# A change to a kernel

A Trainium2 kernel in raw Bass. Each change is traced through the code before it is run; then its result is given, and at the end why.

## The inputs

From the reference program:

~~~python
D_MODEL = 2048
BATCH = 1
SEQ = 512
DEPTH = 1
DEC_BATCH = 8
DEC_SEQ = 8
PAST_LEN = 2048
PAGE_SIZE = 128
D_CONV = D_MODEL // 2
CONV_GROUPS = 8
CONV_W = 31
HEAD_DIM = 128
N_HEADS = (D_MODEL // 2) // HEAD_DIM
N_KV_HEADS = 2
D_ATTN = N_HEADS * HEAD_DIM
D_MIX = D_CONV + D_ATTN
KV_W = N_KV_HEADS * HEAD_DIM
N_IDX_HEADS = 16
IDX_DIM = 64
TOPK_MAX = 256
Q_BLOCK = 128
ROPE_THETA = 10000.0
D_FF = 5632
FFN_CONV_W = 3
EPS = 1e-6
IN_SIZES = [D_CONV, D_CONV, D_ATTN, KV_W, KV_W, N_IDX_HEADS * IDX_DIM, IDX_DIM, N_IDX_HEADS]
IN_SPLITS = [sum(IN_SIZES[:i + 1]) for i in range(len(IN_SIZES) - 1)]
N_IN = sum(IN_SIZES)
kernel_name = 'hymba_conformer_dsa_convffn_step'
_drawn_inputs = setup_inputs
def setup_inputs(seed: int = 0) -> dict:
    key = jax.random.key(seed)
    ks = jax.random.split(key, 32)
    f32 = jnp.float32
    nrm = lambda k, shp, s: jax.random.normal(k, shp, f32) * s
    n_pages = PAST_LEN // PAGE_SIZE
    n_used = DEC_BATCH * n_pages
    n_pool = n_used + max(1, n_used // 4)
    page_table = jax.random.permutation(ks[0], n_pool)[:n_used].reshape(DEC_BATCH, n_pages).astype(jnp.int32)
    D = D_MODEL
    return {
        'x_prompt': nrm(ks[1], (BATCH, SEQ, D), 1.0),
        'x_sample': nrm(ks[2], (DEC_BATCH, DEC_SEQ, D), 1.0),
        'cache_k': nrm(ks[3], (DEPTH, n_pool, PAGE_SIZE, N_KV_HEADS, HEAD_DIM), 1.0),
        'cache_v': nrm(ks[4], (DEPTH, n_pool, PAGE_SIZE, N_KV_HEADS, HEAD_DIM), 1.0),
        'cache_kidx': nrm(ks[5], (DEPTH, n_pool, PAGE_SIZE, IDX_DIM), 1.0),
        'state_conv': nrm(ks[6], (DEPTH, DEC_BATCH, CONV_W - 1, D_CONV), 0.5),
        'state_ffn': nrm(ks[7], (DEPTH, DEC_BATCH, FFN_CONV_W - 1, 2 * D_FF), 1.0),
        'page_table': page_table,
        'c_prompt': nrm(ks[8], (BATCH, D), 1.0),
        'c_sample': nrm(ks[9], (DEC_BATCH, D), 1.0),
        'norm1': 1.0 + nrm(ks[10], (DEPTH, D), 0.02),
        'w_ada': nrm(ks[11], (DEPTH, D, 6 * D), 0.5 * D ** -0.5),
        'b_ada': nrm(ks[12], (DEPTH, 6 * D), 0.02),
        'w_in': nrm(ks[13], (DEPTH, D, N_IN), D ** -0.5),
        'g_q': 1.0 + nrm(ks[14], (DEPTH, HEAD_DIM), 0.02),
        'g_k': 1.0 + nrm(ks[15], (DEPTH, HEAD_DIM), 0.02),
        'w_dw_a': nrm(ks[16], (DEPTH, CONV_W, D_CONV), CONV_W ** -0.5),
        'b_dw_a': nrm(ks[17], (DEPTH, D_CONV), 0.02),
        'gn_g': 1.0 + nrm(ks[18], (DEPTH, D_CONV), 0.02),
        'gn_b': nrm(ks[19], (DEPTH, D_CONV), 0.02),
        'g_o': 1.0 + nrm(ks[20], (DEPTH, HEAD_DIM), 0.02),
        'w_out': nrm(ks[21], (DEPTH, D_MIX, D), D_MIX ** -0.5),
        'norm2': 1.0 + nrm(ks[22], (DEPTH, D), 0.02),
        'w_up': nrm(ks[23], (DEPTH, D, 2 * D_FF), D ** -0.5),
        'w_dw_f': nrm(ks[24], (DEPTH, FFN_CONV_W, 2 * D_FF), FFN_CONV_W ** -0.5),
        'b_dw_f': nrm(ks[25], (DEPTH, 2 * D_FF), 0.02),
        'w_down': nrm(ks[26], (DEPTH, D_FF, D), D_FF ** -0.5),
    }
def setup_inputs(seed=0):
    import zlib
    import numpy as np
    out = dict(_drawn_inputs(seed))
    spreads = {}
    factors = {'g_q': 8.0,
     'g_k': 2.809,
     'b_dw_a': 8.0,
     'gn_g': 38.73,
     'gn_b': 37.044,
     'g_o': 27.162,
     'norm2': 7.809,
     'b_dw_f': 8.0}
    for name, (base, spread) in spreads.items():
        noise = np.random.default_rng([zlib.crc32(name.encode()), seed]).standard_normal(out[name].shape)
        drawn = base * np.exp(spread * noise) if base else spread * noise
        out[name] = __import__('jax').numpy.asarray(drawn.astype(out[name].dtype))
    for name, factor in factors.items():
        out[name] = (out[name] * factor).astype(out[name].dtype)
    return out
~~~

## The kernel

This version passes the check below. Parts that the changes do not touch are left out, as marked.

~~~python
import numpy as np
import concourse.bass as bass
from concourse import mybir
from contextlib import ExitStack
F32 = mybir.dt.float32
F32R = mybir.dt.float32r
BF16 = mybir.dt.bfloat16
I32 = mybir.dt.int32
ACT = mybir.ActivationFunctionType
ALU = mybir.AluOpType
AX = mybir.AxisListType
D, SEQ, DB, DS = 2048, 512, 8, 8
NS = DB * DS
T = SEQ + NS
# ... lines 15 to 20 left out
NIH, IDXD = 16, 64
DFF = 5632
FT = DFF // 128
CW = 31
NC = 9
EPS = 1e-6
C_ZA, C_ZG, C_Q, C_K, C_V, C_QI, C_KI = 0, 1024, 2048, 3072, 3328, 3584, 4608
NIN = 4688
NEW = PAST + DS
# ... lines 30 to 36 stand in the diff
U_ADA = 0
U_IDX = U_ADA + 8 * 8
U_MIX = U_IDX + 9 * 2
U_QKV = U_MIX + 8 * 12
U_ADB = U_QKV + 12 * 2
# ... lines 42 to 44 left out
def const_table():
    cols, parts, at = {}, [], 0
# ... lines 47 to 85 left out
    add("ident", np.eye(128, dtype=np.float32))
    rep = np.zeros((NS, DB, 8, 8), np.float32)
    for b in range(DB):
# ... lines 89 to 91 left out
    pos = np.concatenate([np.arange(SEQ), np.tile(PAST + np.arange(DS), DB)]).astype(np.float32)
# ... lines 93 to 98 left out
class Tally:
    def __init__(self, base, i=0, per=0):
        self.base, self.i, self.per = base, i, per
        self.whole = ADA1 if base < U_QKV else ADA1 + ADA2 if base < U_ADB else ADA1 + ADA2 + ADA3
        self.mix = U_MIX <= base < U_QKV
        self.ring = base + (2 if base >= U_QKV else 0)
    def slot(self, k, n):
        assert self.per % n == 0
        if self.mix:
            return k % 2 if k < 4 else 2 + k % 2
        return (self.ring + k) % n
    def turn(self, k, n):
        if self.mix:
            s = self.slot(k, n)
            before = (U_MIX + 3 - s) // 4
            return before + (2 * self.i + k // 2 if k < 4 else 4 * self.i + (k - 4) // 2)
        late = (-8 if (self.ring + k) % n < 2 else 7) if self.base >= U_QKV else 0
        return (self.ring + k) // n + self.i * (self.per // n) + late
    def index(self, k):
        assert not self.mix or k < 4
        return self.base - self.whole + k + self.i * (self.per - 8 if self.mix else self.per)
class Chain:
    def __init__(self, eng, sem):
        self.eng, self.sem, self.n, self.sym, self.held = eng, sem, 0, 0, 0
# ... lines 123 to 125 left out
    def __call__(self, ins):
        self.raise_(ins)
        self.eng.wait_ge(self.sem, self.n + self.sym)
# ... lines 129 to 131 left out
    def catch(self):
        self.eng.wait_ge(self.sem, self.held + self.sym)
    def enter(self, i, start, per):
        self.start_n, self.per = self.n, per
# ... lines 136 to 140 left out
def layer_program(nc, x_prompt, x_sample, cache_k, cache_v, cache_kidx, state_conv, state_ffn, page_table,
# ... lines 142 to 144 left out
    V, A, G = nc.vector, nc.scalar, nc.gpsimd
    mm, tr = nc.tensor.matmul, nc.tensor.transpose
    ctx = ExitStack()
    with ctx:
        def sb(name, shape, dt=F32):
            return ctx.enter_context(nc.sbuf_tensor(name, shape, dt))
        def at(offset, name, shape, dt=F32):
            with ExitStack() as inner:
                if offset:
                    inner.enter_context(nc.sbuf_tensor(f"below_{name}", [128, offset // 4], F32))
                return inner.enter_context(nc.sbuf_tensor(name, shape, dt))
        def sem(name):
            return ctx.enter_context(nc.semaphore(name))
        ident_t = sb("ident", [128, 128])
        ident = ident_t[:, :]
# ... lines 160 to 185 left out
        ptab = sb("ptab", [1, DB * PAGES], I32)
        Osb = tmp[:, :, :].rearrange("p a b -> p (a b)")[:, 0:1024]
        TB = T * 4
        XB = KT * TB
# ... lines 190 to 196 left out
        o_sc = o_tab + 2 * TB
        scP = at(o_sc, "scP", [128, 3, 512])
# ... lines 199 to 202 left out
        cN = at(5 * D * 4 + 4096, "cN", [NC, D])
        rep32 = at(5 * D * 4 + 4096 + D * 4, "rep32", [NS, 512])
        xT = at(o_w, "xT", [128, KT, T])
        qiT = at(o_w, "qiT", [128, 8, T])
        o = o_w + 8 * TB
# ... lines 208 to 214 stand in the diff
        qiD = at(o + 18944 + TB, "qiD", [128, DB, NIH, DS])
        convT = at(o_w, "convT", [128, 8, T])
        hist = at(o, "hist", [128, CW - 1 + SEQ])
        hs = at(o + 2176, "hs", [128, DB, CW - 1 + DS])
        sg = at(o + 3456, "sg", [128, T])
        yb = at(o + 3456 + TB, "yb", [128, 2, T])
        ye = at(o + 3456 + 3 * TB, "ye", [128, SEQ])
        o_st = o + 3456 + 3 * TB + 4 * SEQ
        stN = at(o_st, "stN", [120, 2, 128])
        cvs = at(o_st + 1024, "cvs", [NS, 2, 128])
        prod = at(o_st + 2048, "prod", [128, DB, DS, CW])
        yc = at(o_st + 2048 + 4 * NS * CW, "yc", [128, T])
        qT = at(o, "qT", [128, 8, T])
        kT = at(o + 8 * TB, "kT", [128, 2, T])
        vNat = at(o + 10 * TB, "vNat", [128, 5, 256])
        vv = at(o + 10 * TB + 5120, "vv", [128, 2, T])
# ... lines 231 to 240 left out
        qD = at(o_tab + PADK * 4 + 8192, "qD", [128, DB, NH, DS])
# ... lines 242 to 245 left out
        gL = at(o_c + (GT + 1) * TB, "gL", [128, GT + 1, T], F32R)
        o_f = o_x + KT * TB
        up = at(o_f, "up", [128, 2, 2 + SEQ])
        us = at(o_f + 4128, "us", [128, 2, DB, 2 + DS])
        sF = at(o_f + 4800, "sF", [128, FT * 2, 2 * DB])
        uS = at(o_f + 10432, "uS", [128, 2, 2 * GT, 2 * DB])
# ... lines 252 to 257 left out
        ps_all = ctx.enter_context(nc.psum_tensor("ps", [128, 8, 512], F32))
        def bank(n, rows=128, c0=0, c1=512):
            return ps_all[0:rows, n, c0:c1]
        def pair(n, rows=128):
            return ps_all[0:rows, n:n + 2, 0:TH]
# ... lines 263 to 291 left out
        s_kd = [sem(f"s_kd{n}") for n in range(KID)]
        s_qsw = sem("s_qsw")
        s_kw, s_kwv, s_kit, s_kie, s_kio = [sem(n) for n in ("s_kw", "s_kwv", "s_kit", "s_kie", "s_kio")]
        s_is, s_ir, s_ia = sem("s_is"), sem("s_ir"), sem("s_ia")
        s_dt, s_de, s_ds, s_dr, s_da = [sem(n) for n in ("s_dt", "s_de", "s_ds", "s_dr", "s_da")]
# ... lines 297 to 326 left out
        def by8(ap):
            return ap.rearrange("p (b t) -> p b t", t=DS)
        def w(eng, s, v):
            if not isinstance(v, int) or v > 0:
                eng.wait_ge(s, v)
        def rows(ap, tiles):
            return ap.rearrange("(k p) n -> p k n", k=tiles)
        def turns(eng, start, end, body, chain=None, per=0):
            body(start)
            if end - start > 1:
                with eng.Fori(start + 1, end) as i:
                    if chain:
                        chain.enter(i, start + 1, per)
                    body(i)
                if chain:
                    chain.leave(end - start - 1)
        def pages_of(eng, dst, cache, b, p0, n, s):
            for k in range(n):
# ... lines 345 to 353 stand in the diff
                sp.wait_ge(s_lo, n + 1)
            def multiplied(n):
                sp.wait_ge(s_au, n + 1)
            def weight(u, k, src, width):
                sp.dma_start(raw[:, u.slot(k, 4), :].rearrange("p (k n) -> p k n", n=width), src)\
                    .then_inc(s_raw[u.slot(k, 4)], 16)
            def chunk(u, k, mat, col, width=128, before=None):
                for h in range(2):
                    if before:
                        before(h)
                    else:
                        taken(u.index(k + h) - 4)
                    s = u.slot(k + h, 4)
                    sp.dma_start(raw[:, s, 0:8 * width].rearrange("p (k n) -> p k n", n=width),
                                 rows(mat[h * 1024:h * 1024 + 1024, bass.ds(col, width)], 8)).then_inc(s_raw[s], 16)
            def ada(u, k, nb, before):
                for m in range(8):
                    before(m)
                    weight(u, k + m, rows(w_ada[0, m * 256:m * 256 + 256, bass.ds(nb * 512, 512)], 2), 512)
            win, wout, wup, wdn = w_in[0], w_out[0], w_up[0], w_down[0]
            sp.dma_start(cN[0:1, :], c_prompt).then_inc(s_c, 16)
            sp.dma_start(cN[1:NC, :], c_sample).then_inc(s_c, 16)
            ada(Tally(U_ADA), 0, 4, lambda m: multiplied(m - 4) if m >= 4 else None)
            with sp.Fori(1, 4) as i:
                ada(Tally(U_ADA, i, 8), 0, i + 4, lambda m: multiplied(i * 8 + m - 4))
            with sp.Fori(4, 8) as i:
                ada(Tally(U_ADA, i, 8), 0, i - 4, lambda m: multiplied(i * 8 + m - 4))
            for c in range(2):
                chunk(Tally(U_IDX), 2 * c, win, C_QI + 128 * c, before=lambda h: multiplied(ADA1 - 4 + 2 * c + h))
            with sp.Fori(1, 4) as i:
                for c in range(2):
                    chunk(Tally(U_IDX, i, 4), 2 * c, win, i * 256 + (C_QI + 128 * c))
            chunk(Tally(U_IDX), 16, win, C_KI, 80)
            sp.wait_ge(s_pt, 16)
            sp.wait_ge(s_X, KT)
            for n in range(0, KID, 2):
# ... lines 390 to 398 left out
            for n in range(KID, 32, 2):
                kid_load(sp, n)
            def half(u, k, h, mat, col):
                s = u.slot(k, 4)
                sp.dma_start(raw[:, s, :].rearrange("p (k n) -> p k n", n=128),
                             rows(mat[h * 1024:h * 1024 + 1024, col:col + 128], 8)).then_inc(s_raw[s], 16)
            def ada_part(u, k, m, nb):
                weight(u, k, rows(w_ada[0, m * 256:m * 256 + 256, nb * 512:nb * 512 + 512], 2), 512)
            def mix_weight(n):
                i, q = n // 4, n % 4
                u = Tally(U_MIX, i, 12)
                taken(u.index(q) - 2)
                half(u, q, q % 2, win, i * 128 + (C_ZG, C_ZA)[q // 2])
            def mix_ada(n):
                i, q = n // 4, n % 4
                u = Tally(U_MIX, i, 12)
                for m in (2 * q, 2 * q + 1):
                    if n:
                        multiplied(ADA1 + 8 * i + m - 2)
                    else:
                        taken(u.index(0) - 4 + m)
                    ada_part(u, 4 + m, m, i + 8)
            w(sp, s_scD, 1)
            mix_weight(0)
            mix_weight(1)
            mix_ada(0)
# ... lines 425 to 430 stand in the diff
                    sp.dma_start(stN[:, :, :], state_conv[0].rearrange("b r c -> (b r) c")[:, i * 128:i * 128 + 128]
                                 .rearrange("(h p) c -> p h c", h=2)).then_inc(s_stn, 16)
                mix_ada(n)
            nat = [(nk_p, nk_s, 0), (nk_p, nk_s, 1), (nv_p, nv_s, 0), (nv_p, nv_s, 1)]
            def kv_out(n):
                dp, ds_, g = nat[n]
                sp.wait_ge(s_ve, n + 1)
                src_p = stage[:, :] if n < 2 else vNat[:, 0:4, g * 128:g * 128 + 128]
                src_s = kS[:, :] if n < 2 else vNat[0:NS, 4, g * 128:g * 128 + 128]
                if n < 2:
                    src_p = src_p.rearrange("p (n d) -> p n d", d=HD)
                sp.dma_start(dp[0, 0, :, g, :].rearrange("(n p) d -> p n d", p=128), src_p).then_inc(s_vo, 16)
# ... lines 443 to 451 stand in the diff
                    kv_out(c - 3)
            for n in range(2, 4):
                kv_out(n)
            def k_pages(n):
                w(sp, s_ktt, 2 * (n - 3))
                if n == 2:
                    sp.wait_ge(s_oe, 4)
                pages_of(sp, lambda k: k_slot(n)[:, k, :], cache_k, n // 4, n % 4 * 4, 4, s_kp[n % 4])
            for n in range(8):
                ada(Tally(U_ADB + 8 * n), 0, 16 + n, lambda m: taken(Tally(U_OUT).index(m) - 4) if n == 0 and m < 4
                    else multiplied(ADA1 + ADA2 + 8 * n + m - 4))
                if n == 0:
                    sp.wait_ge(s_used, Tally(U_OUT).index(0) + 2)
                if n in (1, 2):
                    k_pages(n - 1)
            for n in range(2, 4 * DB):
                k_pages(n)
            sp.wait_ge(s_doe, DB)
            for n in range(5):
                w(sp, s_x2t, 4 * (n - 1))
                src = x_prompt[0, n * 128:n * 128 + 128, :] if n < 4 else x_sample.rearrange("b t d -> (b t) d")
                sp.dma_start(xN2[0:128 if n < 4 else NS, n % 2, :], src).then_inc(s_x2[n % 2], 16)
            for c in range(2):
                chunk(Tally(U_OUT), 2 * c, wout, 128 * c, before=lambda h: multiplied(ADA1 + ADA2 + ADA3 - 4 + 2 * c + h))
            with sp.Fori(1, 8) as i:
                for c in range(2):
                    chunk(Tally(U_OUT, i, 4), 2 * c, wout, i * 256 + 128 * c)
            def up_units(u, k, g, j, rows_of=None):
                for v in range(2):
                    def before(h):
                        taken(u.index(k + 2 * v + h) - 4)
                        if rows_of is not None and h + v == 0:
                            rows_ready(rows_of)
                    chunk(u, k + 2 * v, wup, g * (GT * 128) + (v * DFF + j * 128), before=before)
            def down_unit(u, k, g, m):
                taken(u.index(k) - 4)
# ... lines 488 to 532 left out
        def _(pool):
            G.memset(ones[:, :], 1.0).then_inc(s_ready, 1)
            G.memset(csT[:, :, NC:], 0.0).then_inc(s_ready, 1)
            def lo(u, k, n, width=1024):
                for m in range(k, k + n):
                    pool.wait_ge(s_hi, u.index(m) + 1)
# ... lines 539 to 557 left out
            lo(Tally(U_QKV), 0, 4)
            conv_rows(7)
            with pool.Fori(1, 6) as i:
                lo(Tally(U_QKV, i, 4), 0, 4)
            pool.wait_ge(s_used, Tally(U_OUT).index(0) + 2)
            for b in range(DB):
                w(pool, s_dv, b - 1)
                pages_of(pool, lambda k: Vp[:, b % 2, k, :], cache_v, b, 0, PAGES, s_vp[b % 2])
# ... lines 566 to 572 left out
        def _(act):
            act.dma_start(cst[:, :], consts[:, 0:n_small]).then_inc(s_cst, 16)
            a = cols["ident"][0]
            act.dma_start(ident, consts[:, a:a + 128]).then_inc(s_cst, 16)
# ... lines 577 to 580 left out
            for r, src, n in vec:
                act.dma_start(vN[r:r + n, 0, :], src.rearrange("(r c) -> r c", c=128)).then_inc(s_vec, 16)
# ... lines 583 to 590 left out
            for n in range(5):
                src = x_prompt[0, n * 128:n * 128 + 128, :] if n < 4 else x_sample.rearrange("b t d -> (b t) d")
                act.dma_start(xN[0:128 if n < 4 else NS, n, :], src).then_inc(s_x[n], 16)
# ... lines 594 to 599 left out
            def hi(u, k, n=1, width=1024):
                for m in range(k, k + n):
                    act.wait_ge(s_raw[u.slot(m, 4)], (u.turn(m, 4) + 1) * 16)
                    act.wait_ge(s_used, u.index(m) + 1)
# ... lines 604 to 641 left out
                operand_hi(0, 4 * n + 2, 4 * n + 4)
            hi(Tally(U_IDX), 2, 2)
            with act.Fori(1, 4) as i:
                hi(Tally(U_IDX, i, 4), 0, 4)
            hi(Tally(U_IDX), 16, 2, 640)
# ... lines 647 to 660 stand in the diff
                A.activation(row, row, ACT.Silu, scale=vT[:, 0, bass.ds(i + GN_G, 1)], bias=vT[:, 0, bass.ds(i + GN_B, 1)])\
                    .then_inc(s_cv, 1)
            def squares(i):
                act.wait_ge(s_mu, i + 1)
                A.activation(sq[:, 0, 0:SEQ], bank(6), ACT.Square)
# ... lines 666 to 680 left out
            def state_in(i):
                act.wait_ge(s_stt, i + 1)
                w(act, s_ps, 3 * (i - 1) + 1)
                A.activation(hs[:, :, 0:CW - 1], bank(5, 128, 0, 240).rearrange("p (b r) -> p b r", b=DB), ACT.Copy).then_inc(s_ste, 1)
            def mix(i):
# ... lines 686 to 701 left out
                act.wait_ge(s_used, u.index(1) + 3)
# ... lines 703 to 706 left out
                else:
                    hi(Tally(U_QKV), 0)
# ... lines 709 to 718 left out
            u = Tally(U_QKV)
# ... lines 720 to 741 left out
            for u in range(34):
# ... lines 743 to 750 left out
                S = (u // 8 + 1) * 128
                act.wait_ge(s_mx, u + 1)
                w(act, s_pt_, u - 1)
                A.activation(Pm[:, u % 2, 0:S], bank(u % 2, 128, 0, S), ACT.Exp, bias=small[:, 0, u % 8:u % 8 + 1],
                             accum_out=small[:, 1 + 6 * (u // 8 % 2), u % 8:u % 8 + 1]).then_inc(s_ex, 1)
            for b in range(DB + 1):
                if b < DB:
                    l = 5 * (b % 2)
                    act.wait_ge(s_dm, b + 1)
                    A.activation(Pd[:, 0:PAST], ps_all[0:NS, 4:8, :], ACT.Exp, bias=small[0:NS, 4, 0:1],
# ... lines 761 to 767 left out
            act.wait_ge(s_doe, DB)
            for k in range(KT):
                src = convT[:, k, :] if k < 8 else qT[:, k - 8, :]
                A.activation(XH[:, k, :], src, ACT.Copy).then_inc(s_mh, 1)
# ... lines 772 to 780 left out
            for half in range(2):
                act.wait_ge(s_snt, half + 1)
                if half == 0:
                    A.activation(sF[:, :, :].rearrange("p (h i) r -> p i h r", i=SN_T)[:, 0:8],
                                 ps_all[:, 4:6, :].rearrange("p a (i h r) -> p (a i) h r", h=8, r=16), ACT.Copy).then_inc(s_sne, 1)
# ... lines 786 to 794 left out
            def up_evac(u, k, g, j, v):
                e = 8 * g + 2 * j + v
                ch = g * GT + (j + v * FT)
                act.wait_ge(s_used, u.index(k) + 3)
# ... lines 799 to 810 left out
                A.activation(by8(tmp[:, v, SEQ:T]), us[:, v, :, 0:DS], ACT.Identity, bias=bias, scale=tap).then_inc(s_t0, 1)
# ... lines 812 to 885 left out
        def _(pe):
            pe.sem_inc(s_used, 2)
            def unit(u, m, dst, k0, first, last, width=128, kts=8, k_from=0, nn=0, stride=None, opH=None, opL=None, inc=True,
# ... lines 889 to 891 left out
                for k in range(k_from, kts):
# ... lines 893 to 896 left out
                    for wt, x in ((h, opH), (h, opL), (l, opH)):
                        for t in range(2):
                            st = first and k == 0 and wt is h and x is opH
                            sp_ = last and k == kts - 1 and wt is l
                            ins = mm(dst[:, t, :], wt, x(k0 + k, t), start=st, stop=sp_)
# ... lines 902 to 906 left out
            def gemm(u, k, slot, rows_=128, operand_from=None, quarter=None, middle=None, last_quarter=None):
                for m in range(2):
                    pe.wait_ge(s_lo, u.index(k + m) + 1)
# ... lines 910 to 923 left out
            def ada_unit(u, k, m, bk=4):
                s = u.slot(k + m, 4)
                pe.wait_ge(s_raw[s], (u.turn(k + m, 4) + 1) * 16)
                for kt in (2 * m, 2 * m + 1):
                    g = 32 * (kt % 4)
                    ins = mm(ps_all[g:g + 32, bk, :], csT[:, kt, :], raw[:, s, kt % 2 * 512:kt % 2 * 512 + 512],
                             start=kt < 4, stop=kt >= KT - 4)
                ins.then_inc(s_au, 1)
            def ada_sum(nth, bk=5):
                pe.wait_ge(s_adr, nth + 1)
                w(pe, s_ade, nth)
                for j in range(4):
                    ins = mm(bank(bk, 128, j * NC, j * NC + NC), adr[:, j * 128:j * 128 + 128], cc("fold"),
# ... lines 937 to 940 left out
            for k in range(KT):
                ins = tr(bank(6, 128, k * NC, k * NC + NC), cN[:, k * 128:k * 128 + 128], ident[0:NC, 0:NC])
# ... lines 943 to 945 left out
            for n, r in enumerate(vrows):
                if n == 4:
                    pe.wait_ge(s_cTe, 1)
                ins = tr(bank(7 if n < 4 else 6, 128, n % 4 * 128, n % 4 * 128 + r), vN[0:r, n, :], ident[0:r, 0:r])
# ... lines 950 to 953 left out
            for n in range(20):
# ... lines 955 to 960 left out
                for j in range(4):
                    c = (4 * q + j) * 128
                    ins = tr(bank(n % 4, 128, j * 128, j * 128 + r), xN[0:r, tt, c:c + 128], ident[0:r, 0:r])
                ins.then_inc(s_xt, 1)
            def sums(between):
                for k in range(KT):
# ... lines 967 to 969 left out
                    for t in range(2):
                        ins = mm(bank(6 + t, 128, 0, TH), ones[:, :], sq[:, k % 2, t * TH:t * TH + TH],
# ... lines 972 to 978 left out
            def rot64(c):
                pe.wait_ge(s_tmp, c + 1)
                w(pe, s_rope, c)
                for t in range(2):
                    ins = mm(bank(6 + t, 128, 0, TH), cc("rot64"), tmp[:, c % 2, t * TH:t * TH + TH], start=True, stop=True)
# ... lines 984 to 987 left out
            with pe.Fori(1, 4) as i:
                for c in range(2):
# ... lines 990 to 993 left out
                    for t in range(2):
                        ins = mm(bank(6 + t, 128, 0, TH), cc("rot64"), tmp[:, 1 - c, t * TH:t * TH + TH],
# ... lines 996 to 1001 left out
            for n in range(4):
                mm(bank(2, 128, n * 16, n * 16 + 16), tmp[0:80, 0, n * 128:n * 128 + 128], cc("selw", 80), start=True, stop=True)
            ins = mm(bank(2, 128, 64, 128), cc("expw", 80), tmp[0:80, 0, SEQ:T], start=True, stop=True)
            ins.then_inc(s_kw, 1)
            pe.wait_ge(s_rope, 8)
            for p in (0, 64):
                ins = mm(ps_all[p:p + 64, 1, :], ident[:, 64 - p:128 - p], qiT[:, :, SEQ:T], start=True, stop=True)
            ins.then_inc(s_qsw, 1)
            for t in range(2):
                mm(bank(4 + t, 128, 0, TH), cc("dup", 80), tmp[0:80, 0, t * TH:t * TH + TH], start=True, stop=True)
            for t in range(2):
                ins = mm(bank(6 + t, 128, 0, TH), cc("duprot", 80), tmp[0:80, 0, t * TH:t * TH + TH], start=True, stop=True)
            ins.then_inc(s_rot, 1)
            pe.wait_ge(s_rope, 9)
            for n in range(5):
                r = 128 if n < 4 else NS
                ins = tr(bank(3, r, n * 64, n * 64 + 64), kiT[0:64, n * 128:n * 128 + r], ident[0:64, 0:64])
            ins.then_inc(s_kit, 1)
# ... lines 1020 to 1062 stand in the diff
                w(pe, s_yn, i)
                mm(bank(6), cen[:, :], yb[:, i % 2, 0:SEQ], start=True, stop=True)
                mm(bank(7, 128, 0, NS), cen[:, :], yb[:, i % 2, SEQ:T], start=True, stop=True).then_inc(s_mu, 1)
            def column_sums(slot, done, bk):
                for n in range(5):
                    r = 128 if n < 4 else NS
                    ins = mm(bank(bk, r, 400 + n, 401 + n), sq[:, slot, n * 128:n * 128 + r], ones[:, 0:1], start=True, stop=True)
                ins.then_inc(done, 1)
            def spread(slot, bk):
                for n in range(5):
                    r = 128 if n < 4 else NS
                    ins = mm(bank(bk + n // 4, 128, n % 4 * 128, n % 4 * 128 + r), rs[0:r, slot, n:n + 1].to_broadcast([r, 128]),
                             ident[0:r, 0:r], start=True, stop=True)
# ... lines 1076 to 1082 left out
            def part(u, k, slot, m):
                pe.wait_ge(s_lo, u.index(k) + 1)
                unit(u, k, pair(2 * slot), m * 8, m == 0, m == 1, opH=XHt, opL=XLt)
            def last_rows(i):
                pe.wait_ge(s_ade, i + 9)
                pe.wait_ge(s_a, i + 1)
                mm(bank(5, NS, 64, 192), yS[:, :], ident, start=True, stop=True)
                tr(bank(5, 30, 192, 320), hist[:, SEQ:], ident).then_inc(s_at, 1)
            def state_in(i):
                pe.wait_ge(s_stn, 16 * (i + 1))
                w(pe, s_ae, i)
                for h in range(2):
                    ins = tr(bank(5, 128, h * 120, h * 120 + 120), stN[:, h, :], ident[0:120, 0:120])
# ... lines 1096 to 1127 left out
            def rot(m):
                pe.wait_ge(s_tmp, 10 + (m if m < 2 else m + 2))
                for t in range(2):
                    ins = mm(bank(6 + t, 128, 0, TH), rotG[:, 1 if m < 2 else 0, :], tmp[:, m % 2, t * TH:t * TH + TH],
# ... lines 1132 to 1140 left out
            def natural(src):
                for n in range(4):
                    tr(bank(6, 128, n * 128, n * 128 + 128), src[:, n * 128:n * 128 + 128], ident)
                tr(bank(7, NS, 0, 128), src[:, SEQ:T], ident).then_inc(s_vt, 1)
            u = Tally(U_QKV)
# ... lines 1146 to 1186 left out
            def logits(u):
                blk, h = u // 8, u % 8
                S = (blk + 1) * 128
# ... lines 1190 to 1192 left out
                out = bank(u % 2, 128, 0, S)
                if blk:
                    mm(out, identB[:, :], biasP[:, blk - 1, 0:S], start=True, stop=False)
                else:
                    mm(out, identB[:, :], triB[:, :], start=True, stop=False)
                mm(out, qT[:, h, blk * 128:blk * 128 + 128], kT[:, h // 4, 0:S], start=False, stop=True).then_inc(s_lg, 1)
# ... lines 1199 to 1244 left out
            def d_logits(b):
                pe.wait_ge(s_kte, 8 * b + 8)
                for ch in range(5):
                    S = 512 if ch < 4 else NS
# ... lines 1249 to 1282 left out
            for b in range(DB):
# ... lines 1284 to 1290 left out
                tr(bank(0, 128, 256, 320), Osb[0:NS, 0:128], ident[0:64, 0:64]).then_inc(s_dot, 1)
# ... lines 1292 to 1326 left out
            def state_rows(g, par):
# ... lines 1328 to 1330 left out
                tr(bank(5, 4 * GT, 128, 256), uP[:, par, :, :].rearrange("p q r -> p (q r)"), ident).then_inc(s_fot, 1)
# ... lines 1332 to 1335 left out
            def down(u, k, g, par, m, kts=GT, k_from=0):
                gh = lambda kk, t: gH[:, slot_of(par, kk), t * TH:t * TH + TH]
                gl = lambda kk, t: gL[:, slot_of(par, kk), t * TH:t * TH + TH]
                pe.wait_ge(s_lo, u.index(k) + 1)
# ... lines 1340 to 1368 left out
            def y_tr(n):
                pe.wait_ge(s_dy, 16 * 10 + n + 3)
                w(pe, s_ye, n - 1)
                for t in range(4):
                    tr(bank(n % 2, 128, t * 128, t * 128 + 128), x1T[:, n, t * 128:t * 128 + 128], ident)
                tr(bank(4 + n % 2, NS, 0, 128), x1T[:, n, SEQ:T], ident).then_inc(s_yt, 1)
# ... lines 1375 to 1389 left out
        def _(dve):
            link = Chain(dve, s_dve)
            TT, TS, STT = V.tensor_tensor, V.tensor_scalar, V.scalar_tensor_tensor
# ... lines 1393 to 1397 left out
            V.tensor_copy(identB[:, :], ident)
            TS(cen[:, :], ident, -1.0 / 128, None, ALU.add)
            V.tensor_copy(repB[:, :], rep32[:, :])
            TS(triB[:, :], cc("tri"), -1.0, BLOCKED, ALU.is_lt, ALU.mult)
# ... lines 1402 to 1411 left out
            TS(rotG[:, 0, :], cc("rot128"), v0(G_Q), None, ALU.mult)
            TS(rotG[:, 1, :], cc("rot128"), v0(G_K), None, ALU.mult)
            def x_in(n, bk, s_in, s_out, to=xT):
# ... lines 1415 to 1417 left out
                V.tensor_copy(to[:, 4 * q:4 * q + 4, tt * 128:tt * 128 + r],
# ... lines 1419 to 1421 left out
            def modulation(norm, sc):
                link(STT(modA[:, :, :], adaT[:, sc:sc + KT, :], 1.0, norm().unsqueeze(2).to_broadcast([128, KT, NC]),
                         ALU.add, ALU.mult))
            def operand(n0, sh, scaled):
                at0 = n0 * 2 * KT
                for k in range(KT + 1):
                    if scaled and k % 4 == 0 and k < KT:
                        dve.wait_ge(s_ade, 5 + k // 4)
                    if k < KT:
                        t = tmp[:, k % 2, :]
                        src = xT[:, k, :] if scaled else x1T[:, k, :]
                        if not scaled:
                            link(TT(t, src, rstd[:, :], ALU.mult))
                            src = t
                        TS(t[:, 0:SEQ], src[:, 0:SEQ], modA[:, k, 0:1], adaT[:, sh + k, 0:1], ALU.mult, ALU.add)
                        link(TT(by8(t[:, SEQ:T]), by8(src[:, SEQ:T]), modA[:, k, 1:].unsqueeze(2).to_broadcast([128, DB, DS]),
                                ALU.mult))
                        TT(by8(t[:, SEQ:T]), by8(t[:, SEQ:T]), adaT[:, sh + k, 1:].unsqueeze(2).to_broadcast([128, DB, DS]),
# ... lines 1440 to 1459 left out
            def evac(unit_done, slot, rows_=128, to=tmp):
                dve.wait_ge(s_used, unit_done + 3)
                V.tensor_copy(halves(to[0:rows_, slot, :]), pair(2 * slot, rows_)).then_inc(s_tmp, 1)
            dve.wait_ge(s_tab, 16)
            evac(Tally(U_IDX).index(1), 0)
            evac(Tally(U_IDX).index(3), 1)
            with dve.Fori(1, 4) as i:
                link.enter(i, 1, 2)
                for c in range(2):
                    rope64(c, 2 * i + (c - 1), qiT[:, bass.ds(2 * i + (c - 2), 1), :].rearrange("p a t -> p (a t)"))
                    dve.wait_ge(s_rope, 2 * i + (c - 1))
                    evac(Tally(U_IDX, i, 4).index(2 * c + 1), c)
                link.leave(3)
            rope64(0, 7, qiT[:, 6, :])
            dve.wait_ge(s_rope, 7)
            evac(Tally(U_IDX).index(17), 0, 80)
            rope64(1, 8, qiT[:, 7, :])
            dve.wait_ge(s_rope, 8)
            for_sample = lambda q: q[:, :, SEQ:T].rearrange("p c (b t) -> p b c t", t=DS)
            dve.wait_ge(s_qsw, 1)
            by_head = qiD[:, :, :, :].rearrange("p b (c o) t -> p b c o t", o=2)
            for p, o_ in ((0, 0), (64, 1)):
                for b in range(DB):
                    own, sw = qiT[p:p + 64, :, SEQ + 8 * b:SEQ + 8 * b + 8], bank(1).rearrange("p (c n) -> p c n", c=8)
# ... lines 1484 to 1488 left out
            link(V.memset(W8[:, :, :], 0.0))
            for b in range(DB):
                last = TT(W8[:, b, b * 8:b * 8 + 8], m1[:, b * 8:b * 8 + 8], cc("tmask"), ALU.mult)
# ... lines 1492 to 1495 left out
            TT(kiT[:, :], sq[:, 0, :], rstd[:, :], ALU.add).then_inc(s_rope, 1)
            dve.wait_ge(s_kit, 1)
            V.tensor_copy(stage[:, 0:256], bank(3, 128, 0, 256))
            V.tensor_copy(kS[:, 0:64], bank(3, NS, 256, 320)).then_inc(s_kie, 1)
            for n in range(48):
                j, h = n // 16, n % 16
                S = (j + 2) * 128
# ... lines 1503 to 1521 stand in the diff
            TT(scD[:, PAST:NEW], bank(5, NS, 0, DS), cc("tri8", NS), ALU.add).then_inc(s_scD, 1)
            dve.wait_ge(s_scD, 1)
            def bearer():
                V.memset(dum[:, :], 0.0)
            def take_prompt():
                bearer()
                for j in range(3):
                    last = V.max(out=mx8[:, j, :], in_=scP[:, j, 0:(j + 2) * 128])
                link(last)
                bearer()
                for j in range(3):
                    s = scP[:, j, 0:(j + 2) * 128]
                    last = V.match_replace(out=s, in_to_replace=mx8[:, j, :], in_values=s, imm_value=TAKEN)
                link(last)
            def take_sample():
                bearer()
                link(V.max(out=mx8[0:NS, 3, :], in_=scD[:, :]))
                bearer()
                link(V.match_replace(out=scD[:, :], in_to_replace=mx8[0:NS, 3, :], in_values=scD[:, :], imm_value=TAKEN))
# ... lines 1541 to 1548 left out
            def windows():
                a = hs[:, :, :]
                return bass.AP(a.tensor, a.offset, [list(a.ap[0]), list(a.ap[1]), [1, DS], [1, CW]])
            def mix(i):
                u = Tally(U_MIX, i, 12)
                dve.wait_ge(s_used, u.index(3) + 3)
# ... lines 1555 to 1564 left out
                taps = taps.unsqueeze(1).unsqueeze(1).to_broadcast([128, DB, DS, CW])
                TS(even, hist[:, 0:SEQ], w_tap(i, 0), bias, ALU.mult, ALU.add).then_inc(s_pe_, 1)
                TS(odd, hist[:, 1:1 + SEQ], w_tap(i, 1), None, ALU.mult).then_inc(s_po, 1)
                for k in range(2, CW):
# ... lines 1569 to 1575 left out
                    if k == 8:
                        dve.wait_ge(s_ps, 3 * i + 2)
                        TS(own, own, bias, None, ALU.add).then_inc(s_ps, 1)
                    if k == 14 and i:
                        inverse(0, s_vsq, i)
                    if k == 22 and i == 7:
                        evac(Tally(U_QKV).index(1), 0)
                    if k == 26 and i:
                        norm_group(i - 1)
                    if k % 2 == 0:
                        dve.wait_ge(s_pe_, 16 * i + k // 2)
                        STT(even, hist[:, k:k + SEQ], w_tap(i, k), even, ALU.mult, ALU.add).then_inc(s_pe_, 1)
                    else:
                        dve.wait_ge(s_po, 15 * i + k // 2)
                        STT(odd, hist[:, k:k + SEQ], w_tap(i, k), odd, ALU.mult, ALU.add).then_inc(s_po, 1)
                dve.wait_ge(s_pe_, 16 * i + 16)
                dve.wait_ge(s_po, 15 * i + 15)
# ... lines 1593 to 1598 stand in the diff
                mix(i)
            def rope(m):
                slot = m % 2
                dve.wait_ge(s_rot, m + 10)
                dve.wait_ge(s_qq, m + 1)
                link.hold(STT(tmp[:, slot, :], tmp[:, slot, :], v0(G_K if m < 2 else G_Q), COS, ALU.mult, ALU.mult))
# ... lines 1605 to 1617 left out
            u = Tally(U_QKV)
            evac(u.index(3), 1)
            for n in range(3):
                take_prompt()
            take_sample()
            evac(u.index(5), 0, to=vv)
# ... lines 1624 to 1627 left out
            take_sample()
            for c in range(3, 13):
                if c < 7:
                    take_prompt()
                elif c < 12:
                    take_sample()
# ... lines 1634 to 1644 left out
                if c < 12:
                    take_sample()
                rope(c - 3)
                head(c - 3)
                if c < 12:
                    evac(u.index(2 * c + 1), c % 2, to=vv if c == 3 else tmp)
            dve.wait_ge(s_used, Tally(U_OUT).index(0) + 2)
            for j in range(3):
                S = (j + 2) * 128
                last = TS(biasP[:, j, 0:S], scP[:, j, 0:S], TAKEN_LIM, BLOCKED, ALU.is_ge, ALU.mult)
# ... lines 1655 to 1659 left out
            def o_norm(blk):
# ... lines 1661 to 1665 left out
                o = ps_all[:, b0:b0 + 2, :].rearrange("p a (h d) -> p (a h) d", h=4)
# ... lines 1667 to 1673 left out
            def o_out(blk):
                b0 = 4
                dve.wait_ge(s_ot, blk + 1)
                o = ps_all[:, b0:b0 + 2, :].rearrange("p a (h d) -> p (a h) d", h=4)
                TS(qT[:, :, blk * 128:blk * 128 + 128], o, go, None, ALU.mult).then_inc(s_oe, 1)
# ... lines 1679 to 1683 left out
            for s in range(32 + 4):
# ... lines 1685 to 1688 left out
                if 0 <= s - 1 < 32:
                    u = s - 1
                    S = (u // 8 + 1) * 128
                    dve.wait_ge(s_pt_, u + 1)
                    w(dve, s_pv, u - 1)
                    V.tensor_copy(PTs[:, u % 2, 0:S], bank(2 + u % 2, 128, 0, S)).then_inc(s_pe, 1)
                if s >= 9 and (s - 9) % 8 == 0:
# ... lines 1696 to 1702 stand in the diff
            TT(by8(biasD[:, PAST:PADK]), by8(cc("own", NS)), b8[:, :].unsqueeze(1).to_broadcast([NS, 8, 8]), ALU.add)
            V.tensor_copy(qD[:, :, :, :], for_sample(qT)).then_inc(s_bias, 1)
            def key_out(b):
                for q in range(4):
                    for g in range(2):
# ... lines 1708 to 1712 left out
            def d_max(b):
                dve.wait_ge(s_dl, b + 1)
                V.tensor_reduce(out=sm(4, 1), in_=ps_all[0:NS, 4:8, :], axis=AX.XY, op=ALU.max, negate=True)
# ... lines 1716 to 1720 left out
            for b in range(DB):
# ... lines 1722 to 1729 left out
                if b + 1 < DB:
# ... lines 1731 to 1735 left out
                link(TS(Osb[0:NS, 0:128], bank(0, NS, 128, 256), sm(5, 2), None, ALU.mult))
# ... lines 1737 to 1740 left out
                TS(Osb[0:NS, 0:128], Osb[0:NS, 0:128], sm(5, 4), None, ALU.mult).then_inc(s_dn, 1)
                if b + 2 < DB:
                    key_out(b + 2)
                dve.wait_ge(s_dot, b + 1)
                TS(qT[:, :, SEQ + 8 * b:SEQ + 8 * b + 8], bank(0, 128, 256, 320).rearrange("p (h t) -> p h t", t=DS),
                   go, None, ALU.mult).then_inc(s_doe, 1)
            for k in range(KT):
                src = convT[:, k, :] if k < 8 else qT[:, k - 8, :]
                dve.wait_ge(s_mh, k + 1)
                TT(XL[:, k, :], src, XH[:, k, :].bitcast(F32), ALU.subtract).then_inc(s_X, 1)
# ... lines 1751 to 1754 left out
            def residual(n, slot, gate, done, s_out):
                a, b_ = bank(2 * slot, 128, 0, TH), bank(2 * slot + 1, 128, 0, SEQ - TH)
                gp = adaT[:, bass.ds(n + gate, 1), 0:1].rearrange("p a c -> p (a c)")
                gs = adaT[:, bass.ds(n + gate, 1), 1:NC].rearrange("p a c -> p (a c)").unsqueeze(2).to_broadcast([128, DB, DS])
                row = x1T[:, bass.ds(n, 1), :].rearrange("p a t -> p (a t)")
                link.hold(TT(by8(yS[:, :]), by8(bank(2 * slot + 1, 128, SEQ - TH, TH)), gs, ALU.mult))
                STT(row[:, 0:TH], a, gp, row[:, 0:TH], ALU.mult, ALU.add)
                STT(row[:, TH:SEQ], b_, gp, row[:, TH:SEQ], ALU.mult, ALU.add)
# ... lines 1763 to 1765 left out
            with dve.Fori(0, 8) as i:
                link.enter(i, 0, 2)
                for c in range(2):
                    dve.wait_ge(s_used, Tally(U_OUT, i, 4).index(2 * c + 1) + 3)
# ... lines 1770 to 1778 left out
            def conv3(g, j, v, par):
                e = 8 * g + 2 * j + v
                ch = g * GT + (j + v * FT)
                tap = lambda k: vT[:, 5 + k, bass.ds(ch, 1)]
# ... lines 1783 to 1786 left out
                link.hold(STT(pa, up[:, v, 1:1 + SEQ], tap(1), pa, ALU.mult, ALU.add))
                link(STT(sa, us[:, v, :, 1:1 + DS], tap(1), sa, ALU.mult, ALU.add))
                V.tensor_copy(uS[:, par, v * GT + j, :].rearrange("p (b r) -> p b r", r=2), us[:, v, :, DS:])
                V.tensor_copy(uP[:, par, v * GT + j, :], up[:, v, SEQ:])
                STT(pa, up[:, v, 2:2 + SEQ], tap(2), pa, ALU.mult, ALU.add)
                STT(sa, us[:, v, :, 2:2 + DS], tap(2), sa, ALU.mult, ALU.add).then_inc(s_c3, 1)
# ... lines 1793 to 1805 left out
            def down_out(u, k, g, n):
                if n % 2 == 0:
                    dve.wait_ge(s_dq, 8 * g + (n // 2 + 1))
                else:
                    dve.wait_ge(s_used, u.index(k + n // 2) + 3)
# ... lines 1811 to 1863 left out
~~~

## The check

Each version is built for the chip and then run in the instruction-level simulator with its race detector on. The run must end, and the outputs must be finite and agree with the reference within bounds. A version can fail by a data race, a semaphore race, a deadlock, NaN or inf, wrong values, a read of memory that it has not written, or a refusal by the build. The simulator fills memory that was never written with NaN and refuses most reads of bytes that still belong to an earlier tile.

## Change 1, to the kernel above

~~~diff
--- before.py
+++ after.py
@@ -30,7 +30,6 @@
 PADK = PAST + NS
 K_PROMPT, K_DEC = 128, 256
 OUTSIDE, TAKEN, TAKEN_LIM, BLOCKED = -1e38, -3e38, -2e38, -1e30
-SCORE_BANKS = (4, 6, 7)
 KID = 8
 NG, GT = 11, 4
 SN_T = 11
@@ -208,7 +207,7 @@
         kid = at(o, "kid", [128, KID, 4, IDXD])
         kiT = at(o + 8192, "kiT", [128, T])
         kTb = at(o + 8192 + TB, "kTb", [128, 4, 256])
-        rel = at(o + 12288 + TB, "rel", [128, 2, 512])
+        rel = at(o + 25344, "rel", [128, 4, 512])
         W8 = at(o + 16384 + TB, "W8", [128, DB, NS])
         wN = at(o + 18432 + TB, "wN", [128, 4, 16])
         m1 = at(o + 18688 + TB, "m1", [128, NS])
@@ -345,9 +344,12 @@
                 pg = eng.value_load(ptab[0:1, b * PAGES + p0 + k:b * PAGES + p0 + k + 1], min_val=0, max_val=POOL - 1)
                 eng.dma_start(dst(k), cache[0, bass.ds(pg, 1)].rearrange(
                     "a s g d -> s (a g d)" if len(cache.shape) == 5 else "a s d -> s (a d)")).then_inc(s, 16)
+        def part_of(t):
+            return (t // 8 + t % 2 * 4, t % 8 // 2) if t < 32 else ((t - 32) // 2 + t % 2 * 4, 5)
         def kid_load(eng, n):
             w(eng, s_dt, n - KID + 1)
-            pages_of(eng, lambda k: kid[:, n % KID, (0, 2, 1, 3)[k], :], cache_kidx, n // 4, n % 4 * 4, 4, s_kd[n % KID])
+            b, ch = part_of(n)
+            pages_of(eng, lambda k: kid[:, n % KID, (0, 2, 1, 3)[k], :], cache_kidx, b, ch * 4, 4, s_kd[n % KID])
         @block.sync
         def _(sp):
             def taken(n):
@@ -425,6 +427,9 @@
             for n in range(1, 32):
                 if n < 31:
                     mix_weight(n + 1)
+                else:
+                    taken(Tally(U_QKV).index(0) - 2)
+                    half(Tally(U_QKV), 0, 0, win, C_K)
                 if n % 4 == 1:
                     i = n // 4
                     w(sp, s_stt, i)
@@ -443,9 +448,11 @@
                 sp.dma_start(ds_[0, :, :, g, :].rearrange("b t d -> (b t) d"), src_s).then_inc(s_vo, 16)
             u = Tally(U_QKV)
             n = ADA1 + ADA2
-            before = [lambda: taken(u.index(0) - 2), lambda: taken(u.index(0) - 1), lambda: multiplied(n - 2), lambda: multiplied(n - 1)]
-            for c in range(4):
-                chunk(u, 2 * c, win, C_K + 128 * c, before=(lambda h: before[2 * c + h]()) if c < 2 else None)
+            taken(u.index(0) - 1)
+            half(u, 1, 1, win, C_K)
+            chunk(u, 2, win, C_K + 128, before=lambda h: multiplied(n - 2 + h))
+            for c in range(2, 4):
+                chunk(u, 2 * c, win, C_K + 128 * c)
             for c in range(8):
                 chunk(u, 2 * c + 8, win, C_Q + 128 * c)
                 if c in (3, 4):
@@ -647,14 +654,14 @@
             for n in range(48):
                 S = (n // 16 + 2) * 128
                 act.wait_ge(s_is, n + 1)
-                w(act, s_ia, n - 1)
-                A.activation(rel[:, n % 2, 0:S], bank(6 + n % 2, 128, 0, S), ACT.Relu).then_inc(s_ir, 1)
+                w(act, s_ia, n - 3)
+                A.activation(rel[:, n % 4, 0:S], bank(4 + n % 4, 128, 0, S), ACT.Relu).then_inc(s_ir, 1)
             act.wait_ge(s_ia, 48)
-            for x in range(72):
-                t, a, n = (x // 2, x % 2 * 256, 256) if x < 64 else (x - 32, 0, DS)
-                act.wait_ge(s_ds, x + 1)
-                w(act, s_da, t - 1)
-                A.activation(rel[:, t % 2, a:a + n], bank(SCORE_BANKS[x % 3], 128, 0, n), ACT.Relu).then_inc(s_dr, 1)
+            for t in range(40):
+                S = 512 if t < 32 else DS
+                act.wait_ge(s_ds, t + 1)
+                w(act, s_da, t - 3)
+                A.activation(rel[:, t % 4, 0:S], bank(6 + t % 2, 128, 0, S), ACT.Relu).then_inc(s_dr, 1)
             def silu_conv(i):
                 act.wait_ge(s_yn, i + 1)
                 row = convT[:, bass.ds(i, 1), :].rearrange("p a t -> p (a t)")
@@ -1020,43 +1027,49 @@
             for n in range(48):
                 j, h = n // 16, n % 16
                 S, p = (j + 2) * 128, h % 2 * 64
-                w(pe, s_ir, n - 1)
-                mm(bank(6 + n % 2, 128, 0, S), qiT[p:p + 64, h // 2, (j + 1) * 128:(j + 2) * 128], kiT[p:p + 64, 0:S],
+                if n % 2 == 0:
+                    w(pe, s_ir, n - 2)
+                mm(bank(4 + n % 4, 128, 0, S), qiT[p:p + 64, h // 2, (j + 1) * 128:(j + 2) * 128], kiT[p:p + 64, 0:S],
                    start=True, stop=True).then_inc(s_is, 1)
             pe.wait_ge(s_kie, 1)
             pe.wait_ge(s_kwv, 1)
             pe.wait_ge(s_ir, 48)
-            def k_tr(t):
-                pe.wait_ge(s_kd[t % KID], 64 * (t // KID + 1))
-                w(pe, s_de, t)
-                for k in range(2):
-                    ins = tr(bank(5, 128, k * 128, k * 128 + 128),
-                             kid[:, t % KID, 2 * k:2 * k + 2, :].rearrange("p a d -> p (a d)"), ident)
-                ins.then_inc(s_dt, 1)
+            def k_tr(p):
+                w(pe, s_de, p)
+                for t in (2 * p, 2 * p + 1):
+                    pe.wait_ge(s_kd[t % KID], 64 * (t // KID + 1))
+                    for k in range(2):
+                        c = t % 2 * 256 + k * 128
+                        ins = tr(bank(4, 128, c, c + 128), kid[:, t % KID, 2 * k:2 * k + 2, :].rearrange("p a d -> p (a d)"), ident)
+                    ins.then_inc(s_dt, 1)
             def d_score(t):
+                w(pe, s_dr, t - 1)
+                b = part_of(t)[0]
                 for j in range(2 if t < 32 else 1):
-                    x = 2 * t + j if t < 32 else 32 + t
-                    w(pe, s_dr, x - 2)
-                    b, p = (t // 4 if t < 32 else t - 32), 64 * j
-                    if j == 0 and t < 32:
-                        pe.wait_ge(s_de, t + 1)
+                    p, n = 64 * j, 256 if t < 32 else DS
                     keys = kTb[p:p + 64, t % 4, :] if t < 32 else kiT[0:64, SEQ + 8 * b:SEQ + 8 * b + 8]
-                    mm(bank(SCORE_BANKS[x % 3], 128, 0, 256 if t < 32 else DS), qiD[p:p + 64, b, :, :].rearrange("p c t -> p (c t)"),
-                       keys, start=True, stop=True).then_inc(s_ds, 1)
+                    ins = mm(bank(6 + t % 2, 128, j * n, j * n + n), qiD[p:p + 64, b, :, :].rearrange("p c t -> p (c t)"),
+                             keys, start=True, stop=True)
+                ins.then_inc(s_ds, 1)
             def d_sum(t):
-                b, ch = (t // 4, t % 4) if t < 32 else (t - 32, 5)
+                b, ch = part_of(t)
                 S = 512 if t < 32 else DS
-                pe.wait_ge(s_dr, 2 * t + 2 if t < 32 else t + 33)
-                mm(bank(ch, NS, 0, S), W8[:, b, :], rel[:, t % 2, 0:S], start=(b == 0), stop=(b == DB - 1)).then_inc(s_da, 1)
+                g = 32 * (b // 4)
+                pe.wait_ge(s_dr, t + 1)
+                mm(ps_all[g:g + 32, ch, 0:S], W8[:, b, g:g + 32], rel[:, t % 4, 0:S], start=(b % 4 == 0), stop=(b % 4 == 3))\
+                    .then_inc(s_da, 1)
             k_tr(0)
-            for t in range(40):
-                if t + 1 < 32:
-                    k_tr(t + 1)
-                d_score(t)
-                if t == 33:
-                    pe.wait_ge(s_de, 32)
-                if t:
-                    d_sum(t - 1)
+            for p in range(20):
+                if p + 1 < 16:
+                    k_tr(p + 1)
+                if p < 16:
+                    pe.wait_ge(s_de, p + 1)
+                d_score(2 * p)
+                d_score(2 * p + 1)
+                if p:
+                    d_sum(2 * p - 2)
+                    d_sum(2 * p - 1)
+            d_sum(38)
             d_sum(39)
             def group_center(i):
                 pe.wait_ge(s_y, i + 1)
@@ -1503,19 +1516,18 @@
                 dve.wait_ge(s_ir, n + 1)
                 wt = wN[:, j + 1, h:h + 1]
                 if h == 0:
-                    TS(scP[:, j, 0:S], rel[:, n % 2, 0:S], wt, None, ALU.mult).then_inc(s_ia, 1)
+                    TS(scP[:, j, 0:S], rel[:, n % 4, 0:S], wt, None, ALU.mult).then_inc(s_ia, 1)
                 else:
-                    STT(scP[:, j, 0:S], rel[:, n % 2, 0:S], wt, scP[:, j, 0:S], ALU.mult, ALU.add).then_inc(s_ia, 1)
+                    STT(scP[:, j, 0:S], rel[:, n % 4, 0:S], wt, scP[:, j, 0:S], ALU.mult, ALU.add).then_inc(s_ia, 1)
                 dve.wait_ge(s_ia, n + 1)
             for j in range(3):
                 dg = scP[:, j, (j + 1) * 128:(j + 2) * 128]
                 last = TT(dg, dg, cc("tri"), ALU.add)
             link(last)
-            for t in range(32):
-                dve.wait_ge(s_dt, t + 1)
-                if t >= 4:
-                    dve.wait_ge(s_ds, 2 * t - 6)
-                V.tensor_copy(kTb[:, t % 4, :], bank(5, 128, 0, 256)).then_inc(s_de, 1)
+            for p in range(16):
+                dve.wait_ge(s_dt, 2 * p + 2)
+                w(dve, s_ds, 2 * p - 2)
+                V.tensor_copy(kTb[:, 2 * p % 4:2 * p % 4 + 2, :], bank(4).rearrange("p (a c) -> p a c", a=2)).then_inc(s_de, 1)
             dve.wait_ge(s_da, 40)
             for ch in range(4):
                 V.tensor_copy(scD[:, ch * 512:ch * 512 + 512], bank(ch, NS))
@@ -1593,6 +1605,7 @@
                 TT(even, even, odd, ALU.add).then_inc(s_y, 1)
                 if i < 7:
                     take_prompt()
+                    take_sample()
             V.memset(hist[:, 0:CW - 1], 0.0)
             dve.wait_ge(s_tab, 32)
             for i in range(8):
@@ -1696,7 +1709,7 @@
                     o_norm((s - 9) // 8)
                 if s >= 10 and (s - 10) % 8 == 0:
                     o_out((s - 10) // 8)
-                if s < 32:
+                if s < 18:
                     take_half(s)
             link(TS(b8[:, :], scD[:, PAST:NEW], TAKEN_LIM, BLOCKED, ALU.is_ge, ALU.mult))
             link(TS(biasD[:, 0:PAST], scD[:, 0:PAST], TAKEN_LIM, BLOCKED, ALU.is_ge, ALU.mult))
~~~

### Trace

1. Hunks in order:
 - `SCORE_BANKS` is deleted.
 - `rel` moves to `o + 25344` with four slots.
 - `part_of` maps tile t to (b, chunk), and `kid_load` uses it.
 - SP issues QKV half 0 at n == 31, then half 1 and chunk 2 separately.
 - ACT relus use `rel[n % 4]`, banks 4..7 for prompt and 6/7 for sample; there is one sample relu per tile, so 40 in all.
 - PE prompt scores use banks 4..7. `k_tr` takes pairs in bank 4. `d_score` puts both halves in one bank. `d_sum` writes 32 rows at `g`.
 - DVE reads `rel[n % 4]` and evacuates key pairs in 16 trips.
 - `mix` gains `take_sample()` for i < 7, and `take_half` runs for s < 18.

2. Space. T = 576 and TB = 2304. `kTb` is at 10496..14592 above `o`, W8 at 18688..20736, wN to 20992, m1 to 21248, and qiD (8·16·8·4 = 4096 bytes) to 25344. `rel` takes 8192 bytes, 25344..33536, and touches none of these. Conv buffers: `o_st` is 12416, prod spans 14464..22400, and yc ends at 24704, below `rel`. `vNat` (23040..28160) and `vv` (28160..32768) overlap `rel`, but they belong to the QKV phase, after s_scD. xT ends at o + 18432. Bytes 32768..33536 have no printed owner; the offsets `o_w` and `o_tab` are left out, so nothing is concluded there.

3. Prompt scores. PE at even n waits `s_ir >= n - 2`, so relus 0..n-3 are done. Score n takes bank 4 + n%4, last read by relu n-4, and score n+1 takes the bank of relu n-3. At n = 4 the wait is 2, covering relus 0 and 1; at n = 46 it is 44, covering relus 42 and 43. ACT waits `s_ia >= n - 3`, so DVE has finished n-4, the previous user of the `rel` slot. Are banks 4 and 5 free at n = 0? They held the `dup` product, and PE waits `s_rope >= 9`, raised by the final kiT add. The lines between the product and that add are left out, but the sum consumes `sq` and `rstd`, formed before it. Bank 3 is still being copied then, and it is not among 4..7.

4. Tile mapping. t = 0 gives (0,0), 1 gives (4,0), 2 gives (0,1), 8 gives (1,0), 31 gives (7,3), 32 gives (0,5), and 39 gives (7,5). Each b and chunk occurs once. Loads and sums use the same function, so pages `ch * 4` land in score columns ch·512. The order (0,2,1,3) puts pages 0,1 on partitions 0..63 and 2,3 on 64..127, which matches columns 0..255 and 256..511 of the new score bank.

5. Key pairs. `k_tr(p)` waits `s_de >= p`, so bank 4 has been emptied of pair p-1. Its columns are 0..511. The first use follows `s_ir >= 48`. DVE waits `s_dt >= 2p + 2`, then `s_ds >= 2p - 2`. For p = 2, s_ds 2 means tiles 0 and 1 are scored, which frees kTb slots 0 and 1. For p = 15, s_ds 28 covers tiles 26 and 27, the users of slots 2 and 3. `2 * p % 4` is 0 or 2. The copy shapes are both [128, 2, 256]. `kid_load(n)` waits s_dt n-7, raised after tile n-8's transposes.

6. Progress. At step p PE runs `k_tr(p + 1)`, needing s_de p+1, hence s_ds 2p-2, already 2p from earlier steps. `d_score(2p+1)` needs s_dr 2p. Relu 2p-1 needs s_da 2p-4, and sums through 2p-3 were issued in step p-1. Steps 16..19 use kiT. Step 19 issues sums 36 and 37, then 38 and 39 follow, so s_da reaches 40. There is no cycle. The removed `s_de >= 32` wait protected bank 5 from the transposes, which are now in bank 4.

7. Score and relu buffers. Score t waits s_dr t-1, so relu t-2, the last reader of bank 6 + t%2, is done. Relu t waits s_da t-3, so sum t-4 has read slot t%4. The first sample relu follows `s_ia >= 48`, when DVE has left all four slots. One s_ds on the second matmul covers both, since matmuls complete in program order.

8. Do the two halves of `d_score` collide? Operands start at partitions 0 and 64, so they are different row tiles with K = 64, and both write bank 6 + t%2 on all quadrants with no wait between them. The Trainium skill's PSUM page warns that different row tiles writing one bank × quadrant together raise PSUM_COLLISION on the chip. The old code gave successive halves different banks. On silicon this is a real risk. The check is the simulator's race detector: the writes are on one queue, to disjoint columns 0..255 and 256..511, and the only cross-engine reader waits for the later one. Whether the detector models concurrency between row tiles does not follow from the printed lines. The item stays open as the main risk. Written bits are unaffected: the second start clears bits but no data, and neither half is accumulated.

9. `d_sum` groups. For bank 0 the order is b = 0, 4, 0 + 1, 4 + 1 and so on. Does the start at b = 4 clear the group of b = 0? The outputs are partitions 0..31 and 32..63, separate quadrants, and the PSUM page makes the zero region bank × written quadrants. `ada_unit` interleaves four such groups in one bank and relies on the same rule. Start at b%4 == 0 and stop at b%4 == 3 match the order for every chunk, including bank 5. W8 holds b's weights in columns 8b..8b+7, inside g..g+31, and zeros elsewhere after the memset. Rows 0..63 are all written before DVE reads at s_da 40. Both sums have K = 128, so there is one row tile; different column tiles may share the bank.

10. QKV loads. U_QKV = 178 and ring 180 give half 0 slot 0 and half 1 slot 1. At n = 31, `taken(index(0) - 2)` covers mix weight 30, the last user of slot 0. This continues the pattern of `mix_weight(n + 1)`, which precedes `mix_ada(n)` and waits for weight n-1, so no new cycle appears. Then `taken(index(0) - 1)` covers slot 1. Chunk 2 keeps waits `multiplied(n - 2)` and `multiplied(n - 1)` with n = ADA1 + ADA2. Source rows and columns equal the old ones, and the order per slot and s_raw is unchanged.

11. Top-k rounds. The need is 256/8 = 32. Before: 1 + 1 sample rounds, 5 for c = 7..11, 9 for c = 3..11, and 32 halves = 16, total 32. After: 7 + 16 + 18/2 = 32, reading a half as one max or one replace; the body of `take_half` is left out. The added calls read scD after `dve.wait_ge(s_scD, 1)`. Inside `take_sample` both steps are chained by `link`, and take_prompt followed by take_sample already occurs. mx8 slot 3 is separate from 0..2. scD already had to survive the mix phase. An even stop at s = 18 ends on a replacement.

12. Weighing. Slot, bank, semaphore and round counts all close. The riskiest new access is `bank(6 + t % 2, 128, j * n, j * n + n)` from two row tiles. For detection by byte overlap, disjoint columns and PE program order close it. A detector of row-tile conflicts would report a PSUM bank conflict first. The unseen owner of 768 bytes is a lesser doubt. The forecast is a pass, with B as the alternative.

Verdict before the run: it passes the check (chance of passing: 72 in 100).

### Result

The version failed with a data race.

~~~text
PsumBankConflict: PSUM bank conflict (core 0): PE WRITE(ps) and the earlier PE WRITE(ps) both use PSUM bank 6, partitions 0-31, and nothing orders them: the earlier instruction is PE instruction #1249 and engine PE is only synchronized with PE instructions through #1244. PSUM collision: two Tensor Engine matmuls from different row tiles (stationary operands at SBUF partitions 0 and 64, tiling mode 64x128) write the same PSUM bank quadrant (partitions 0-127 and 0-127) without ordering. The PE array runs different row tiles of one tiling mode concurrently; on trn2 this is NRT error 1004 (PSUM_COLLISION) at 4 or more fp32 columns per matmul and silently wrong sums at 1-2 columns.
Prior Instruction I-10549 :  PE Matmult wait:S[s_de]>=1 out=[dt.float32@ps_set+3072:[[4096, 128], [1, 256]]] in=[dt.float32@kTb_set:[[1024, 64], [1, 256]], dt.float32@qiD_set:[[1024, 64], [1, 128]]] start_tensor_calc=True stop_tensor_calc=True tile_size=(64, 128) tile_position=(0, 0) 
Current Instruction I-10550 :  PE Matmult out=[dt.float32@ps_set+3328:[[4096, 128], [1, 256]]] in=[dt.float32@kTb_set+65536:[[1024, 64], [1, 256]], dt.float32@qiD_set+65536:[[1024, 64], [1, 128]]] start_tensor_calc=True stop_tensor_calc=True tile_size=(64, 128) tile_position=(64, 0)  update:S[s_ds]++1
~~~

## Trying a fix

Step 8 found it. In `d_score(0)`, I-10549 reads `kTb` and `qiD` at partition 0, I-10550 at 64; both write bank 6 with no wait between. A wait on the first half's own increment keeps one relu per tile and bank 4 for key pairs.

~~~diff
--- before.py
+++ after.py
@@ -660,5 +660,5 @@
             for t in range(40):
                 S = 512 if t < 32 else DS
-                act.wait_ge(s_ds, t + 1)
+                act.wait_ge(s_ds, 2 * t + 2 if t < 32 else t + 33)
                 w(act, s_da, t - 3)
                 A.activation(rel[:, t % 4, 0:S], bank(6 + t % 2, 128, 0, S), ACT.Relu).then_inc(s_dr, 1)
@@ -1049,7 +1049,8 @@
                     p, n = 64 * j, 256 if t < 32 else DS
                     keys = kTb[p:p + 64, t % 4, :] if t < 32 else kiT[0:64, SEQ + 8 * b:SEQ + 8 * b + 8]
-                    ins = mm(bank(6 + t % 2, 128, j * n, j * n + n), qiD[p:p + 64, b, :, :].rearrange("p c t -> p (c t)"),
-                             keys, start=True, stop=True)
-                ins.then_inc(s_ds, 1)
+                    if j:
+                        pe.wait_ge(s_ds, 2 * t + 1)
+                    mm(bank(6 + t % 2, 128, j * n, j * n + n), qiD[p:p + 64, b, :, :].rearrange("p c t -> p (c t)"),
+                       keys, start=True, stop=True).then_inc(s_ds, 1)
             def d_sum(t):
                 b, ch = part_of(t)
@@ -1527,5 +1528,5 @@
             for p in range(16):
                 dve.wait_ge(s_dt, 2 * p + 2)
-                w(dve, s_ds, 2 * p - 2)
+                w(dve, s_ds, 4 * p - 4)
                 V.tensor_copy(kTb[:, 2 * p % 4:2 * p % 4 + 2, :], bank(4).rearrange("p (a c) -> p a c", a=2)).then_inc(s_de, 1)
             dve.wait_ge(s_da, 40)
~~~

Each half now raises `s_ds`, and the second half waits for 2t + 1, so the two row tiles never overlap in a bank. Tiles 0 to 31 bring the count to 64 and the last eight to 72; the relu and `kTb` waits are rescaled to match. The new wait needs only the matmul just before it, so it adds no cycle. Prompt scores alternate banks already. What remains is a fault hidden behind this one, in the sums, the buffers or the later top-k rounds. Chance of passing: 82 in 100.

The patched version passed the check.

The run confirms that a wait on the first half's increment ends the bank conflict, and that the rescaled `s_ds` counts hold; the patched version was not run on a chip. The patch cures the fault by ordering the two writes. It gives up the overlap of a tile's two halves on the PE array. A bank rotation like the removed `SCORE_BANKS` would also separate them, but a tile's scores would then no longer share one bank for its relu.

## Why change 1 failed

The rule, stated by the message and by the Trainium skill's PSUM page, is that different row tiles of one tiling mode run concurrently and may not write one bank × quadrant unordered; disjoint columns do not help. Before the change, `SCORE_BANKS[x % 3]` gave neighbouring halves different banks, and `w(pe, s_dr, x - 2)` waited for the relu of x-3, the bank's previous user. A chip would be harmed: 256 fp32 columns per matmul is well above the 4 at which error 1004 appears.

The trace in hindsight. Step 8 found the exact pair and the rule, then left it open with "Whether the detector models concurrency between row tiles does not follow from the printed lines", and step 12 forecast a pass. A bank conflict counts as a data race in this check, and the skill's PSUM page puts this synchronization on software. The passing code's bank rotation with its `s_dr` wait was a further sign that the halves had to be kept apart.

Step 12's "Slot, bank, semaphore and round counts all close" is false for the banks, since the pair of step 8 still shared one. Its "For detection by byte overlap, disjoint columns and PE program order close it" holds only for such a detector and does not close the item: matmuls that start and complete in program order still overlap.

Step 7 is right about completion order for `s_ds`, but that does not separate the two writes. The step 2 doubt about 768 bytes did not matter: the patched version keeps `rel` at the same place and passes.

To carry over. When a change packs matmuls of one tiling mode whose operands start at different partitions (here 0 and 64, K = 64) into one PSUM bank and quadrant, require a wait or an explicit drain between them, or separate banks; disjoint columns and the PE queue do not order them.
